# A change to a kernel

A Trainium2 kernel in raw Bass. Each change is traced through the code before it is run; then its result is given, and at the end why.

## The inputs

From the reference program:

~~~python
D_MODEL = 1024
BATCH = 1
SEQ = 1024
DEPTH = 1
MEM_LEN = 256
D_MIX = D_MODEL
GLA_WIDTH = D_MIX // 2
GLA_HEADS = 4
GLA_DV = GLA_WIDTH // GLA_HEADS
GLA_DK = GLA_DV // 2
GLA_KEY_WIDTH = GLA_HEADS * GLA_DK
GATE_RANK = 16
GATE_TAU = 16.0
CHUNK = 64
CONV_WIDTH = D_MIX - GLA_WIDTH
CONV_KERNEL = 31
IN_SIZES = (GLA_KEY_WIDTH, GLA_KEY_WIDTH, GLA_WIDTH, GLA_WIDTH, GATE_RANK, GATE_RANK, 2 * CONV_WIDTH)
IN_WIDTH = sum(IN_SIZES)
XATTN_HEADS = 4
XATTN_DH = D_MODEL // XATTN_HEADS
N_EXPERTS = 32
TOP_K = 4
D_FF_EXPERT = D_MODEL
SWIGLU_ALPHA = 1.702
SWIGLU_LIMIT = 7.0
MOE_BLOCK = 128
RMS_EPS = 1e-6
LN_EPS = 1e-5
kernel_name = "hybrid_gla_conformer_moe_encoder"
_drawn_inputs = setup_inputs
def setup_inputs(seed: int = 0) -> dict:
    key = jax.random.key(seed)
    ks = jax.random.split(key, 32)
    f32 = jnp.float32
    nrm = lambda k, shape, s: jax.random.normal(k, shape, f32) * s
    L = DEPTH
    return {
        "x": nrm(ks[0], (BATCH, SEQ, D_MODEL), 1.0),
        "mem": nrm(ks[1], (BATCH, MEM_LEN, D_MODEL), 1.0),
        "norm_mix_g": 1.0 + nrm(ks[2], (L, D_MODEL), 0.02),
        "w_in": nrm(ks[3], (L, D_MODEL, IN_WIDTH), D_MODEL ** -0.5),
        "gate_w2_fwd": nrm(ks[4], (L, GATE_RANK, GLA_KEY_WIDTH), GATE_RANK ** -0.5),
        "gate_b_fwd": nrm(ks[5], (L, GLA_KEY_WIDTH), 0.1),
        "gate_w2_bwd": nrm(ks[6], (L, GATE_RANK, GLA_KEY_WIDTH), GATE_RANK ** -0.5),
        "gate_b_bwd": nrm(ks[7], (L, GLA_KEY_WIDTH), 0.1),
        "gla_norm_g": 1.0 + nrm(ks[8], (L, GLA_DV), 0.02),
        "conv_w": nrm(ks[9], (L, CONV_KERNEL, CONV_WIDTH), CONV_KERNEL ** -0.5),
        "conv_b": nrm(ks[10], (L, CONV_WIDTH), 0.02),
        "conv_ln_g": 1.0 + nrm(ks[11], (L, CONV_WIDTH), 0.02),
        "conv_ln_b": nrm(ks[12], (L, CONV_WIDTH), 0.02),
        "w_out": nrm(ks[13], (L, D_MIX, D_MODEL), D_MIX ** -0.5),
        "norm_xattn_g": 1.0 + nrm(ks[14], (L, D_MODEL), 0.02),
        "norm_mem_g": 1.0 + nrm(ks[15], (L, D_MODEL), 0.02),
        "xattn_wq": nrm(ks[16], (L, D_MODEL, D_MODEL), D_MODEL ** -0.5),
        "xattn_wk": nrm(ks[17], (L, D_MODEL, D_MODEL), D_MODEL ** -0.5),
        "xattn_wv": nrm(ks[18], (L, D_MODEL, D_MODEL), D_MODEL ** -0.5),
        "xattn_wo": nrm(ks[19], (L, D_MODEL, D_MODEL), D_MODEL ** -0.5),
        "norm_ffn_g": 1.0 + nrm(ks[20], (L, D_MODEL), 0.02),
        "router_w": nrm(ks[21], (L, D_MODEL, N_EXPERTS), D_MODEL ** -0.5),
        "router_b": nrm(ks[22], (L, N_EXPERTS), 0.01),
        "exp_w_up": nrm(ks[23], (L, N_EXPERTS, D_MODEL, 2 * D_FF_EXPERT), D_MODEL ** -0.5),
        "exp_b_up": nrm(ks[24], (L, N_EXPERTS, 2 * D_FF_EXPERT), 0.02),
        "exp_w_down": nrm(ks[25], (L, N_EXPERTS, D_FF_EXPERT, D_MODEL), D_FF_EXPERT ** -0.5),
        "exp_b_down": nrm(ks[26], (L, N_EXPERTS, D_MODEL), 0.02),
        "final_norm_g": 1.0 + nrm(ks[27], (D_MODEL,), 0.02),
    }
def setup_inputs(seed=0):
    import zlib
    import numpy as np
    out = dict(_drawn_inputs(seed))
    spreads = {}
    factors = {'norm_xattn_g': 4.807,
     'norm_mem_g': 3.534,
     'exp_b_up': 5.799,
     'exp_b_down': 17.812,
     'final_norm_g': 9.719,
     'norm_ffn_g': 3.727,
     'router_b': 6.42}
    for name, (base, spread) in spreads.items():
        noise = np.random.default_rng([zlib.crc32(name.encode()), seed]).standard_normal(out[name].shape)
        drawn = base * np.exp(spread * noise) if base else spread * noise
        out[name] = __import__('jax').numpy.asarray(drawn.astype(out[name].dtype))
    for name, factor in factors.items():
        out[name] = (out[name] * factor).astype(out[name].dtype)
    return out
~~~

## The kernel

This version passes the check below. Parts that the changes do not touch are left out, as marked.

~~~python
from contextlib import ExitStack
import concourse.bass as bass
from concourse import mybir
F = mybir.dt.float32
FR = mybir.dt.float32r
BF = mybir.dt.bfloat16
I32 = mybir.dt.int32
U32 = mybir.dt.uint32
U8 = mybir.dt.uint8
ALU = mybir.AluOpType
ACT = mybir.ActivationFunctionType
X = mybir.AxisListType.X
P = 128
S = 1024
# ... lines 15 to 18 left out
GH, GDV, GDK = 4, 128, 64
# ... lines 20 to 29 left out
E = 32
TOPK = 4
# ... lines 32 to 39 left out
CAP = P + TAIL
NVIS = (S * TOPK + E * (CAP - 1)) // CAP
NV = NVIS + 3
# ... lines 43 to 48 left out
def build(nc, A):
    with ExitStack() as ctx:
# ... lines 51 to 55 left out
        assert arena is not None
# ... lines 57 to 112 left out
        before = sb("before", [P, P], F, 198)
# ... lines 114 to 167 left out
        usedb = sb("usedb", [P, 1], I32, 200.5)
# ... lines 169 to 173 left out
        NRAW, NSPL = 6, 4
        raw = [sb(f"raw{i}", [P, 4, 512], F, 8 * i if i < 4 else 32 + 8 * i) for i in range(NRAW)]
        whi = sb("whi", [P, NSPL, 4, 512], FR, 96)
        wlo = sb("wlo", [P, NSPL, 4, 512], FR, 32)
# ... lines 178 to 245 left out
        s_bsel, s_g, s_upr, s_sg, s_hid, s_ht, s_hhi, s_hlo = (
            sem(n) for n in ("bias_selector", "glu_clamped", "up_banks_read", "expert_sigmoid", "hidden",
                             "hidden_turned", "hidden_hi", "hidden_lo"))
        s_yev, s_yst = sem("rows_drained"), sem("rows_stored")
        s_low, s_tsum = sem("tail_low_part_copied"), sem("tail_parts_added")
# ... lines 251 to 303 left out
        w_up, w_dn = A["exp_w_up"][0], A["exp_w_down"][0]
# ... lines 305 to 307 left out
        def wait_lo(eng, t, c):
            eng.wait_ge(s_wlv, 12 * t + c - 3)
        def wait_raw(eng, t, c):
            eng.wait_ge(s_raw[chunk_slot(c, NRAW)], 16 * 12 // NRAW * t + 16 * ((c - 4) // NRAW + 1))
        def wait_multiplied(eng, t, c):
            eng.wait_ge(s_wmm, 12 * t + c - 3)
        block = ctx.enter_context(nc.Block())
        @block.sync
        def _(sp):
            sp.dma_start(mem_tm[:], mem_in).then_inc(norms["m"]["loaded"], 16)
            for i in range(4):
                sp.dma_start(xres[:, 2 * i:2 * i + 2, :], x_in[:, 2 * i:2 * i + 2, :]).then_inc(s_xld[i], 16)
            for g, (w, c0) in enumerate(chunks):
                if 2 <= g < N_IN + NR:
                    last = used[min(g, N_IN + 1) - 2]
                    sp.wait_ge(s_mm[last[0]], last[1])
                elif g >= NR:
                    sp.wait_ge(s_mm[used[g - NR][0]], used[g - NR][1])
                if g == g_out:
                    sp.wait_ge(s_ket, 8)
                if g == g_out + 1:
                    sp.wait_ge(s_op, 32)
                sp.dma_start(ring[:, slot_of[g]], w[:, c0:c0 + 256].rearrange("(k p) n -> p k n", p=P)
                             ).then_inc(s_ring[slot_of[g]], 16)
                if g == 18 + NR:
                    sp.wait_ge(s_const, 1)
                    fresh_rows = acc_dram[S:S + 2 * P, :].rearrange("(p b) (r c) -> p (b r) c", p=P, c=P)
                    sp.dma_start(fresh_rows, ones[:].unsqueeze(1).broadcast_to(
                        [P, fresh_rows.shape[1], P])).then_inc(s_xre, 16)
                    sp.wait_ge(s_oe, 2 * 16)
                    sp.dma_start(xres[:], x_in).then_inc(s_xre, 16)
# ... lines 339 to 348 stand in the diff
                    j = c - 8
                    w, e, col = w_dn, e_dn, 512 * (j // 2)
                src = w[bass.ds(e, 1), 512 * (j % 2):512 * (j % 2 + 1), col:col + 512]
                sp.dma_start(raw[chunk_slot(c, NRAW)][:], src.rearrange("e (k p) n -> p (e k) n", p=P)
                             ).then_inc(s_raw[chunk_slot(c, NRAW)], 16)
# ... lines 354 to 360 stand in the diff
            for t in range(TT):
                sp.wait_ge(s_bdr, 2 * (t + 1))
                sp.dma_start(acc_dram[P * t:P * (t + 1), :], xres[:, t, :]).then_inc(s_acc, 16)
            sp.wait_ge(s_acc, 16 * TT)
            for c in range(8, 4 + NRAW):
                load_chunk(0, c, e0, None, fresh=True)
            for c in range(4 + NRAW, 12):
# ... lines 368 to 383 stand in the diff
            for t in range(TT):
                sp.wait_ge(s_fo, t + 1)
                sp.dma_start(out_v[:, t, :], fo[:, t, :]).then_inc(s_out, 16)
            sp.wait_ge(s_out, 16 * TT)
        @block.gpsimd
        def _(pool):
            nc.gpsimd.memset(ones[:], 1.0).then_inc(s_const, 1)
            nc.gpsimd.memset(W2[:], 0.0).then_inc(s_w2z, 1)
            pool.wait_ge(s_const, 1)
            nc.gpsimd.affine_select(out=ident[:], in_=ones[:], compare_op=ALU.is_equal, fill=0.0, base=0,
                                    pattern=[[-1, P]], channel_multiplier=1).then_inc(s_const, 1)
            nc.gpsimd.affine_select(out=before[:], in_=ones[:], compare_op=ALU.is_gt, fill=0.0, base=0,
                                    pattern=[[1, P]], channel_multiplier=-1).then_inc(s_const, 1)
            nc.gpsimd.iota(xor[:], pattern=[[1, 32]], base=0, channel_multiplier=0).then_inc(s_const, 1)
            nc.gpsimd.iota(mtmp[:].bitcast(I32), pattern=[[0, 32]], base=0, channel_multiplier=1).then_inc(s_const, 1)
            nc.gpsimd.iota(pid[:], pattern=[[P, 8]], base=1, channel_multiplier=1,
                           allow_small_or_imprecise_dtypes=True).then_inc(s_const, 1)
            nc.gpsimd.iota(iot[:], pattern=[[1, P]], base=0, channel_multiplier=0,
# ... lines 402 to 405 left out
            def w_out_lo(c):
                pool.wait_ge(s_dhi, N_IN + c + 1)
                slot = slot_of[g_out + c]
                nc.gpsimd.tensor_tensor(ringL[:, slot], ring[:, slot], wuH[c % 2][:].bitcast(F), ALU.subtract
# ... lines 410 to 429 left out
            for rows in (b1, b2):
                part(nc.gpsimd.tensor_tensor(bstage[rows, :], bstage[rows, :], bup[rows, :], ALU.subtract))
            for rows in (b1, b2):
                part(nc.gpsimd.tensor_copy(bup[rows, :], bstage[rows, :]))
            part(nc.gpsimd.tensor_tensor(bstage[b2, :], bstage[b2, :], bup[b2, :], ALU.subtract))
            part(nc.gpsimd.tensor_copy(bup[b2, :], bstage[b2, :]))
            pool.wait_ge(s_gx, 1)
            part(nc.gpsimd.tensor_tensor(bdn3[b1, :], bdn[b1, :], bdn3[b1, :].bitcast(F), ALU.subtract))
# ... lines 438 to 443 left out
                if not isinstance(t, int):
                    nc.gpsimd.tensor_tensor(vt[:, 3, 1:2], pmod[:, 0:1], pmod[:, 1:2], ALU.mult)
            def gather():
                for b, rows in ((0, P), (1, TAIL)):
                    nc.gpsimd.indirect_dma_start(xs[0:rows, b, :], None, h3_dram,
                                                 bass.IndirectOffsetOnAxis(ap=idxc[0:rows, b:b + 1], axis=0)
                                                 ).then_inc(s_xsl, 16)
            def scatter(t, first=False):
                if not first:
                    pool.wait_ge(s_yev, 4 * t + 8)
                    pool.wait_ge(s_yst, 32 * t + 32)
                pool.wait_ge(s_tab, 1)
                nc.gpsimd.tensor_copy(idxs[:], TS[:, bass.ds(2 * t, 2)]).then_inc(s_six, 1)
                pool.wait_ge(s_acc, 16 * TT)
                pool.wait_ge(s_six, 1 if first else t + 2)
                nc.gpsimd.tensor_tensor(vt[:, 3, 0:1], pmod[:, 0:1], pmod[:, 1:2], ALU.subtract)
                for b, rows in ((0, P), (1, TAIL)):
                    nc.gpsimd.indirect_dma_start(acc_dram, bass.IndirectOffsetOnAxis(ap=idxs[0:rows, b:b + 1], axis=0),
# ... lines 462 to 468 stand in the diff
            nc.gpsimd.memset(glu[:], 0.0).then_inc(s_ybz, 1)
            nc.gpsimd.memset(hid[:], 0.0).then_inc(s_ybz, 1)
            pool.wait_ge(s_xt, 1)
            index_columns(1)
            gather()
            pool.wait_ge(s_xt, 2)
            index_columns(2)
# ... lines 476 to 487 stand in the diff
            act.dma_start(gmb[:], A["norm_mix_g"][0].partition_broadcast(P)).then_inc(s_gain, 16)
            act.dma_start(W2[0:RANK, 0, :], A["gate_w2_fwd"][0]).then_inc(s_par, 16)
            act.dma_start(W2[RANK:2 * RANK, 1, :], A["gate_w2_bwd"][0]).then_inc(s_par, 16)
            for row, name, n in ((GM, "norm_mem_g", 8),
                                 (ZB, "gate_b_fwd", 2), (ZB + 2, "gate_b_bwd", 2), (CB, "conv_b", 4),
                                 (LG_, "conv_ln_g", 4), (LB, "conv_ln_b", 4)):
                act.dma_start(PVr[row:row + n, :], A[name][0].rearrange("(k p) -> k p", p=P)).then_inc(s_par, 16)
            act.dma_start(CWr[:], A["conv_w"][0].rearrange("j (c p) -> (j c) p", p=P)).then_inc(s_par, 16)
            act.dma_start(ngb[:], A["gla_norm_g"][0].partition_broadcast(P)).then_inc(s_par, 16)
            def norm_stats(n, src, tiles):
                N = norms[n]
                for t in range(tiles):
                    if n == "m":
                        act.wait_ge(N["loaded"], 16)
                    elif n == "x":
                        act.wait_ge(s_xld[t // 2], 16)
                    elif n == "y":
                        act.wait_ge(s_dr["out"], 24 + t + 1)
# ... lines 506 to 810 left out
            def split_hi(t, c, first=False):
                wait_raw(act, t, c)
                if not first:
                    wait_multiplied(act, t, c - NSPL)
                nc.scalar.copy(whi[:, chunk_slot(c, NSPL), :], raw[chunk_slot(c, NRAW)][:]).then_inc(s_whi, 1)
            def has_tail(t):
                return act.value_load(VT[0:1, 1, bass.ds(t, 1)], min_val=0, max_val=1)
# ... lines 818 to 824 left out
            def tokens_hi(t):
                both = has_tail(t)
                with act.If(both >= 1):
# ... lines 828 to 830 left out
            def hidden_hi(t, both):
                with act.If(both >= 1):
                    turned_hi(s_ht, t, hhi, htl, True, s_hhi)
                with act.Else():
                    turned_hi(s_ht, t, hhi, htl, False, s_hhi)
            def no_low_part(count, place=2):
                nc.scalar.copy(smx[:, 1, place:place + 1], smx[:, 0, 0:1]).then_inc(s_low, count)
            def tail_low(t, c, i, tail):
                if not tail:
                    if i == 3:
                        no_low_part(4)
                    return
                wait_multiplied(act, t, c)
                if i < 2:
                    if not (isinstance(t, int) and t == 0):
                        act.wait_ge(s_g if i == 0 else s_upr, 2 * t)
                else:
                    act.wait_ge(s_g if i == 2 else s_upr, 2 * t + 1)
                nc.scalar.copy(low_up[0:TAIL, i % 2, :], PS[TAIL:P, 2 * (i % 2) + 1, :]).then_inc(s_low, 1)
            def expert_sigmoid(t, i, blocks):
# ... lines 851 to 860 stand in the diff
                with act.If(both >= 1):
                    main_rows()
                    nc.scalar.activation(low_dn[0:TAIL, i, :], PS[TAIL:P, 2 * i + 1, :], ACT.Identity,
                                         scale=row_gate[TAIL:P, bass.ds(2 * t - 1, 1)]).then_inc(s_low, 1)
                with act.Else():
                    main_rows()
                    if i == 1:
                        no_low_part(2, 3)
            for c in range(4, 8):
                split_hi(0, c, first=True)
# ... lines 871 to 877 stand in the diff
            both0 = has_tail(0)
            def first_visit(tail):
                blocks = 2 if tail else 1
                tail_low(0, 5, 0, tail)
                split_hi(0, 8)
                expert_sigmoid(0, 0, blocks)
                split_hi(0, 9)
                split_hi(0, 10)
                tail_low(0, 7, 1, tail)
                split_hi(0, 11)
                tail_low(0, 9, 2, tail)
                split_hi(1, 0)
                expert_sigmoid(0, 1, blocks)
                split_hi(1, 1)
                tail_low(0, 11, 3, tail)
                split_hi(1, 2)
            with act.If(both0 >= 1):
                first_visit(True)
            with act.Else():
                first_visit(False)
            no_low_part(2, 3)
            tokens_hi(1)
            hidden_hi(0, both0)
            def up_of_visit(t, tail):
                blocks = 2 if tail else 1
                tail_low(t, 1, 0, tail)
                split_hi(t, 5)
                expert_sigmoid(t, 0, blocks)
                split_hi(t, 6)
                tail_low(t, 3, 1, tail)
                split_hi(t, 7)
                split_hi(t, 8)
                tail_low(t, 5, 2, tail)
                split_hi(t, 9)
                expert_sigmoid(t, 1, blocks)
# ... lines 913 to 920 stand in the diff
                    with act.If(both >= 1):
                        up_of_visit(t, True)
                    with act.Else():
                        up_of_visit(t, False)
                    tokens_hi(t + 1)
                    split_hi(t + 1, 0)
                    drain_rows(t, 0, both_last)
                    split_hi(t + 1, 1)
# ... lines 929 to 934 stand in the diff
            nc.scalar.activation(smx[:, 0, 2:3], smx[:, 0, 0:1], ACT.Sqrt)
            for t in range(TT):
                act.wait_ge(s_sum[t // 2], 16)
                if t:
                    act.wait_ge(s_fa, t)
                nc.scalar.activation(sqs[:], xres[:, t, :], ACT.Square, accum_out=st8[:, 0, t:t + 1]
                                     ).then_inc(s_fa, 1)
                if t:
                    root_by_scalar(t - 1)
            root_by_scalar(TT - 1)
        @block.vector
        def _(dve):
            dve.wait_ge(s_const, 5)
            nc.vector.tensor_tensor(xor[:], xor[:], mtmp[:].bitcast(I32), ALU.bitwise_xor).then_inc(s_mask, 1)
            dve.wait_ge(s_mask, 1)
            nc.vector.tensor_scalar(xor[:], xor[:], 31, None, ALU.bitwise_and).then_inc(s_mask, 1)
            for l, s in enumerate(LEVELS[2:]):
                dve.wait_ge(s_mask, 2 * l + 2)
# ... lines 953 to 1003 left out
            def x_lo(t):
                cols = slice(P * t, P * (t + 1))
                for b in range(2):
                    dve.wait_ge(s_xh, 2 * t + b + 1)
                    pieces = ((0, 4),) if b == 0 else ((4, 6), (6, 8))
                    for k0, k1 in pieces:
                        dst = xL[0][:, k0:k1, cols] if k0 < 6 else xL[1][:, :, cols]
                        turned = PS[:, 2 * (t % 4) + b, P * (k0 - 4 * b):P * (k1 - 4 * b)]
                        ins = nc.vector.tensor_tensor(dst, turned.rearrange("p (k c) -> p k c", c=P),
                                                      xH[:, k0:k1, cols].bitcast(F), ALU.subtract)
# ... lines 1014 to 1016 left out
            def w_in_lo(c):
                dve.wait_ge(s_dhi, c + 1)
                nc.vector.tensor_tensor(wiL[:, slot_of[c]], ring[:, slot_of[c]], wiH[c % 2][:].bitcast(F),
                                        ALU.subtract).then_inc(s_wil, 1)
# ... lines 1021 to 1074 left out
            def y_lo(i):
                dve.wait_ge(s_yh, 2 - i)
                two = slice(2 * i, 2 * i + 2)
                nc.vector.tensor_tensor(yL[:, two, :], yT[:, two, :], yH[i][:].bitcast(F), ALU.subtract
# ... lines 1079 to 1092 left out
            def cumulated(p):
                dve.wait_ge(s_zln, 2 * (p + 1))
                nc.vector.tensor_tensor(EX[:], EX[:], KQ[:], ALU.subtract).then_inc(s_la, 1)
# ... lines 1096 to 1107 left out
                nc.vector.tensor_tensor(Rb[:], EX[:, 1, :], Rb[:], ALU.subtract).then_inc(s_rb, 1)
# ... lines 1109 to 1111 left out
            def exponents(l):
# ... lines 1113 to 1117 left out
                nc.vector.tensor_tensor(K_[:, :, 0, :], bref, B_[:, :, 0, :], ALU.subtract)
                nc.vector.tensor_tensor(K_[:, :, 1, :], rref, R_[:, :, 1, :], ALU.subtract).then_inc(s_sub, 1)
                nc.vector.tensor_tensor(Q_[:, :, 0, :], R_[:, :, 0, :], rref, ALU.subtract)
                nc.vector.tensor_tensor(Q_[:, :, 1, :], B_[:, :, 1, :], bref, ALU.subtract).then_inc(s_sub, 1)
            def exponents_to_ends():
                nc.vector.tensor_tensor(wins(EX[:, 0, :]), tot(0), wins(Bf[:]), ALU.subtract).then_inc(s_sub, 1)
                nc.vector.tensor_tensor(wins(EX[:, 1, :]), tot(1), wins(Rb[:]), ALU.subtract).then_inc(s_sub, 1)
# ... lines 1125 to 1151 left out
            def states(p, first, last):
                for n in range(first, last):
# ... lines 1154 to 1214 left out
            nc.vector.tensor_tensor(ringL[:, slot], ring[:, slot], wuH[0][:].bitcast(F), ALU.subtract
# ... lines 1216 to 1225 left out
            half = TT * GH // 2
            for b in range(2):
                hs = slice(half * b, half * (b + 1))
                nc.vector.tensor_tensor(og[:, hs], og[:, hs], st8[:, 3, hs].unsqueeze(2).broadcast_to([P, half, P]),
# ... lines 1230 to 1241 left out
            for b in range(2):
                for c in range(CT):
                    dve.wait_ge(s_ae, CT * b + c + 1)
                    cols = slice(512 * b, 512 * (b + 1))
                    nc.vector.tensor_tensor(aL[:, c, cols], PS[:, 2 * c + b, :], aH[:, c, cols].bitcast(F),
                                            ALU.subtract).then_inc(s_al, 1)
            dve.wait_ge(s_xre, 32)
            add_residual("out")
            def wq_lo(c):
                slot = slot_of[len(chunks) - 8 + c]
                dve.wait_ge(s_dhi, N_IN + 4 + c + 1)
                nc.vector.tensor_tensor(ringL[:, slot], ring[:, slot], wqH[c % 2][:].bitcast(F), ALU.subtract
                                        ).then_inc(s_dlv, 1)
            def hidden_states_lo(t):
                for b in range(2):
                    dve.wait_ge(s_hh, 2 * t + b + 1)
                    cols = slice(P * t, P * (t + 1))
                    nc.vector.tensor_tensor(hL[b][:, :, cols],
                                            PS[:, 2 * (t % 4) + b, :].rearrange("p (k c) -> p k c", k=4),
                                            hH[:, 4 * b:4 * b + 4, cols].bitcast(F), ALU.subtract
# ... lines 1262 to 1266 left out
            def wo_lo(c):
                dve.wait_ge(s_dhi, N_IN + 8 + c + 1)
                nc.vector.tensor_tensor(woL[c % 2][:], ring[:, slot_of[len(chunks) - 4 + c]], woH[c % 2][:].bitcast(F),
                                        ALU.subtract).then_inc(s_dlv, 1)
            def xout_lo(h):
                for b in range(4):
                    dve.wait_ge(s_ax, 4 * h + b + 1)
                    k, cols = 2 * h + b // 2, slice(512 * (b % 2), 512 * (b % 2 + 1))
                    nc.vector.tensor_tensor(oxL[:, k, cols], PS[:, 4 + b, :], oxH[:, k, cols].bitcast(F),
                                            ALU.subtract).then_inc(s_axl, 1)
# ... lines 1277 to 1329 left out
            def step(ins):
                nonlocal rt
                rt += 1
                ins.then_inc(s_rt, 1)
                dve.wait_ge(s_rt, rt)
            step(nc.vector.tensor_copy(IXf[:], IX[:]))
            step(nc.vector.tensor_tensor(Gt[:], MX[:, :, 0:TOPK], MX[:, :, 0:1].broadcast_to([P, TT, TOPK]),
                                         ALU.subtract))
# ... lines 1338 to 1356 left out
            pst, nvis, vend, vst, rows_end = (ex1[:, i, :] for i in range(5))
# ... lines 1358 to 1361 left out
            step(nc.vector.tensor_copy(nvis, exi[:, 1, :]))
            step(nc.vector.tensor_tensor_scan(out=vend, data0=ones[:, 0:E], data1=nvis, initial=0.0,
                                              op0=ALU.mult, op1=ALU.add))
            step(nc.vector.tensor_tensor(vst, vend, nvis, ALU.subtract))
            step(nc.vector.tensor_scalar(pst, vst, 2048.0, None, ALU.mult))
            step(nc.vector.scalar_tensor_tensor(out=rows_end, in0=vst, scalar=float(CAP), in1=PS[:, 7, 0:E],
                                                op0=ALU.mult, op1=ALU.add))
            dve.wait_ge(s_gx, 3)
            step(nc.vector.tensor_tensor(GD3[:, :, 2, :], GD[:], GD3[:, :, 0, :].bitcast(F), ALU.subtract))
            assert rt == RT_LO
            ve, vb, v2, v_edge = (vcol[:, i:i + 1] for i in range(4))
            step(nc.vector.tensor_scalar(vhot[:], vend, pid[:, 0:1], None, ALU.is_lt))
            step(nc.vector.tensor_reduce(ve, vhot[:], X, ALU.add))
            step(nc.vector.tensor_scalar(ve, ve, float(E - 1), None, ALU.min))
            step(nc.vector.tensor_scalar(vdiag[:, 0, :], ident[:, 0:NV], ve, None, ALU.mult))
            step(nc.vector.scalar_tensor_tensor(out=vhot[:], in0=iot[:, 0:E], scalar=ve, in1=rows_end,
                                                op0=ALU.is_equal, op1=ALU.mult))
            step(nc.vector.tensor_reduce(vb, vhot[:], X, ALU.add))
# ... lines 1380 to 1386 stand in the diff
            for k in range(TOPK):
                step(nc.vector.tensor_tensor(tA[:, :, k, :], OH[:, :, k, :], slot0[:], ALU.mult))
            dve.wait_ge(s_rk, 3)
            step(nc.vector.tensor_copy(VT[:].rearrange("p a v -> p (a v)"), PS[:, 5, 0:2 * NV]))
            assert rt == RT_VT
            step(nc.vector.tensor_scalar(pmi[:, 0:1], pmi[:, 0:1], E - 1, None, ALU.bitwise_and))
            step(nc.vector.tensor_copy(pmod[:, 0:1], pmi[:, 0:1]))
            step(nc.vector.tensor_scalar(EB[:], PS[:, 5, 0:NV], pmod[:, 0:1], None, ALU.is_equal))
            step(nc.vector.tensor_reduce(df[:, 0, :], tA.rearrange("p t k e -> p (t k) e"), X, ALU.add))
            step(nc.vector.tensor_copy(di[:, 0, :], df[:, 0, :]))
            step(nc.vector.tensor_scalar(di[:, 1, :], di[:, 0, :], 2047, None, ALU.bitwise_and))
            step(nc.vector.tensor_scalar(di[:, 2, :], di[:, 0, :], 11, None, ALU.arith_shift_right))
            step(nc.vector.tensor_copy(df[:, 0:2, :], di[:, 1:3, :]))
            step(nc.vector.tensor_scalar(di[:, 0, :], di[:, 1, :], 6, None, ALU.arith_shift_right))
            step(nc.vector.tensor_scalar(di[:, 1, :], di[:, 0, :], 11.0, None, ALU.mult))
            step(nc.vector.tensor_scalar(di[:, 0, :], di[:, 1, :], 5, None, ALU.arith_shift_right))
            step(nc.vector.tensor_copy(df[:, 2, :], di[:, 0, :]))
            step(nc.vector.scalar_tensor_tensor(out=df[:, 0, :], in0=df[:, 2, :], scalar=float(TAIL), in1=df[:, 0, :],
# ... lines 1405 to 1435 left out
            def lo_by_vector(t, c):
                dve.wait_ge(s_whi, 12 * t + c - 3)
                nc.vector.tensor_tensor(wlo[:, chunk_slot(c, NSPL), :], raw[chunk_slot(c, NRAW)][:],
                                        whi[:, chunk_slot(c, NSPL), :].bitcast(F), ALU.subtract
                                        ).then_inc(s_wlv, 1)
            def has_tail(t):
                return dve.value_load(VT[0:1, 1, bass.ds(t, 1)], min_val=0, max_val=1)
            def turned_lo(t, split, hi, lo, tl, tail, done):
                dve.wait_ge(split, t + 1)
                flat = lambda ap, i: ap[:, 4 * i:4 * i + 4, :].rearrange("p k c -> p (k c)")
                for i in range(2):
                    ins = nc.vector.tensor_tensor(flat(lo, i), PS[:, 4 + i, :], flat(hi, i).bitcast(F), ALU.subtract)
                if tail:
                    ins = nc.vector.tensor_tensor(tl[:, :, 1, :], PS[:, 6, :].rearrange("p (k c) -> p k c", c=TAIL),
                                                  tl[:, :, 0, :].bitcast(F), ALU.subtract)
                ins.then_inc(done, 1)
            def tokens_lo(t):
                both = has_tail(t)
                with dve.If(both >= 1):
# ... lines 1455 to 1457 left out
            def hidden_lo(t, both):
                with dve.If(both >= 1):
# ... lines 1460 to 1462 left out
            def tail_sum(t, i, dst):
                dve.wait_ge(s_low, 6 * t + i + 1)
# ... lines 1465 to 1469 left out
            def clamp_glu(t, c, i, tail, first=False):
                wait_multiplied(dve, t, c)
                if not first:
# ... lines 1473 to 1478 left out
                ins.then_inc(s_g, 1)
            def hidden(t, c, i, tail):
                cols = slice(512 * i, 512 * (i + 1))
                blocks = 2 if tail else 1
                wait_multiplied(dve, t, c)
                if not (isinstance(t, int) and t == 0):
                    dve.wait_ge(s_ht, t)
                ins = nc.vector.tensor_scalar(hid[:, 0, cols], PS[:, 2, :], LIMIT, -LIMIT, ALU.min, ALU.max)
                if tail:
                    tail_sum(t, 2 * i + 1, hid[0:TAIL, 1, cols])
                    dve.wait_ge(s_tsum, 4 * t + 2 * i + 2)
                    ins = nc.vector.tensor_scalar(hid[0:TAIL, 1, cols], hid[0:TAIL, 1, cols], LIMIT, -LIMIT,
                                                  ALU.min, ALU.max)
                elif i == 1:
                    nothing_to_add(s_tsum, 4)
                ins.then_inc(s_upr, 1)
                dve.wait_ge(s_sg, 2 * t + i + 1)
                nc.vector.tensor_tensor(glu[:, 0:blocks, :], glu[:, 0:blocks, :], sgm[:, 0:blocks, :],
                                        ALU.mult).then_inc(s_hid, 1)
                dve.wait_ge(s_hid, 4 * t + 2 * i + 1)
                dve.wait_ge(s_upr, 2 * t + i + 1)
# ... lines 1500 to 1509 stand in the diff
                                                       in1=low_dn[0:TAIL, i, :], op0=ALU.mult, op1=ALU.add
# ... lines 1511 to 1517 stand in the diff
                lo_by_vector(0, c)
            tokens_lo(0)
            both0 = has_tail(0)
            for c in (7, 8):
                lo_by_vector(0, c)
            dve.wait_ge(s_ybz, 3)
            def first_visit(tail):
                clamp_glu(0, 5, 0, tail, first=True)
                lo_by_vector(0, 9)
                lo_by_vector(0, 10)
                hidden(0, 7, 0, tail)
                lo_by_vector(0, 11)
                clamp_glu(0, 9, 1, tail)
                lo_by_vector(1, 0)
                lo_by_vector(1, 1)
                wait_multiplied(dve, 0, 11)
                bias_selector(1)
                hidden(0, 11, 1, tail)
            with dve.If(both0 >= 1):
                first_visit(True)
            with dve.Else():
                first_visit(False)
            lo_by_vector(1, 2)
            tokens_lo(1)
            hidden_lo(0, both0)
            def up_of_visit(t, tail):
                clamp_glu(t, 1, 0, tail)
                lo_by_vector(t, 5)
                lo_by_vector(t, 6)
                hidden(t, 3, 0, tail)
                lo_by_vector(t, 7)
                lo_by_vector(t, 8)
                clamp_glu(t, 5, 1, tail)
                lo_by_vector(t, 9)
                lo_by_vector(t, 10)
                wait_multiplied(dve, t, 7)
# ... lines 1554 to 1561 stand in the diff
                    with dve.If(both >= 1):
                        up_of_visit(t, True)
                    with dve.Else():
                        up_of_visit(t, False)
                    tokens_lo(t + 1)
                    lo_by_vector(t + 1, 0)
                    lo_by_vector(t + 1, 1)
# ... lines 1569 to 1574 stand in the diff
                dve.wait_ge(s_fi, t + 1)
                nc.vector.scalar_tensor_tensor(out=fo[:, t, :], in0=xres[:, t, :], scalar=st8[:, 3, t:t + 1],
                                               in1=fgb[:], op0=ALU.mult, op1=ALU.mult).then_inc(s_fo, 1)
            dve.wait_ge(s_ffg, 16)
            for t in range(TT):
                dve.wait_ge(s_fa, t + 1)
                nc.vector.tensor_scalar(st8[:, 1, t:t + 1], st8[:, 0, t:t + 1], 1.0 / D, RMS_EPS, ALU.mult,
                                        ALU.add).then_inc(s_fv, 1)
                if t:
                    final(t - 1)
            final(TT - 1)
        @block.tensor
        def _(pe):
            pe.wait_ge(s_const, 2)
            pe.wait_ge(s_par, 10 * 16)
            pe.transpose(PS[:, 6, 0:NPV], PVr[0:NPV, :], ident[0:NPV, 0:NPV]).then_inc(s_pvt, 1)
            pe.transpose(PS[:, 7, 0:TAPS * CT], CWr[:], ident[0:TAPS * CT, 0:TAPS * CT]).then_inc(s_pvt, 1)
            pe.wait_ge(s_pvc, 2)
            def norm_turn(n, tiles):
# ... lines 1594 to 1676 left out
            def scores(p, l):
# ... lines 1678 to 1681 left out
                else:
# ... lines 1683 to 1685 left out
                    elif l >= 2:
# ... lines 1687 to 1713 left out
            def updates(p, first, last):
                if first == 0:
                    pe.wait_ge(s_kev, 4 * (p + 1))
                for i in range(first, last):
# ... lines 1718 to 1937 left out
            def has_tail(t):
                return pe.value_load(VT[0:1, 1, bass.ds(t, 1)], min_val=0, max_val=1)
# ... lines 1940 to 1948 left out
            def turn_tokens(t, both):
                pe.wait_ge(s_xsl, 32 * (t + 1))
                with pe.If(both >= 1):
# ... lines 1952 to 1954 left out
            def turn_hidden(t, both):
                pe.wait_ge(s_hid, 4 * t + 4)
                pe.wait_ge(s_xlo, t + 2)
                with pe.If(both >= 1):
# ... lines 1959 to 1961 left out
            def products(i, tail, hi, lo, tl, k0, slot, begins, stop, bias=None):
                o, ot = PS[:, 2 * (i % 2), :], PS[:, 2 * (i % 2) + 1, :]
                for kk in range(4):
                    k = k0 + kk
                    wh, wl = whi[:, slot, kk, :], wlo[:, slot, kk, :]
                    first = begins and kk == 0
                    pe.matmul(o, hi[:, k, :], wh, start=first and bias is None, stop=False)
                    pe.matmul(o, hi[:, k, :], wl, start=False, stop=False)
                    ins = pe.matmul(o, lo[:, k, :], wh, start=False, stop=stop and kk == 3)
                    if tail:
                        both_parts = tl[:, k].rearrange("p a c -> p (a c)")
                        pe.matmul(ot, both_parts, wh, start=first, stop=False)
                        if first and bias is not None:
# ... lines 1975 to 1977 left out
            def up(t, both, c0):
                def all_groups(tail):
                    for i in range(4):
                        if i == 0:
                            if c0 == 0:
                                pe.wait_ge(s_yev, 4 * t)
                        elif i == 2:
                            pe.wait_ge(s_g, 2 * t + 1)
                        elif i == 3:
                            pe.wait_ge(s_upr, 2 * t + 1)
                        bias = bup[:, UPCOL[i]:UPCOL[i] + 512]
                        pe.matmul(PS[:, 2 * (i % 2), :], SEL[:], bias, start=True, stop=False)
                        for half in range(2):
                            c = c0 + 2 * i + half
                            wait_lo(pe, t, c)
                            products(i, tail, xhi, xlo, xtl, 4 * half, chunk_slot(c, NSPL), half == 0, half == 1, bias)
                pe.wait_ge(s_xlo, t + 1)
                pe.wait_ge(s_bsel, t + 1)
                with pe.If(both >= 1):
# ... lines 1997 to 2008 stand in the diff
                with pe.If(both >= 1):
# ... lines 2010 to 2016 stand in the diff
            pe.wait_ge(s_xlo, 1)
            both1 = has_tail(1)
            turn_tokens(1, both1)
            turn_hidden(0, both0)
            tail_now = pe.alloc_register()
# ... lines 2022 to 2029 stand in the diff
                    both_next = has_tail(t + 1)
                    pe.wait_ge(s_hlo, t)
                    turn_tokens(t + 1, both_next)
                    down(t, last)
                    turn_hidden(t, now)
# ... lines 2035 to 2040 stand in the diff
        "exp_b_up", "exp_w_down", "exp_b_down", "final_norm_g"]
def kernel(**inputs):
    import numpy as np
    from concourse import bacc
    from concourse.bass_utils import run_bass_kernel_spmd
    nc = bacc.Bacc("TRN2", target_bir_lowering=False, num_devices=1)
    arrays, aps = {}, {}
    for name in _INS:
        a = np.ascontiguousarray(inputs[name])
        arrays["in_" + name] = a
        aps[name] = nc.dram_tensor("in_" + name, a.shape, mybir.dt.from_np(a.dtype), kind="ExternalInput").ap()
    aps["out"] = nc.dram_tensor("out_y", (1, S, D), F, kind="ExternalOutput").ap()
    build(nc, aps)
    r = run_bass_kernel_spmd(nc, [arrays], core_ids=[0])
    return r.results[0]["out_y"]
~~~

## The check

Each version is built for the chip and then run in the instruction-level simulator with its race detector on. The run must end, and the outputs must be finite and agree with the reference within bounds. A version can fail by a data race, a semaphore race, a deadlock, NaN or inf, wrong values, a read of memory that it has not written, or a refusal by the build. The simulator fills memory that was never written with NaN and refuses most reads of bytes that still belong to an earlier tile.

## Change 1, to the kernel above

~~~diff
--- before.py
+++ after.py
@@ -339,10 +339,13 @@
             for t in range(TT):
                 sp.wait_ge(norms["z"]["scaled"], t + 1)
                 sp.dma_start(h3_dram[P * t:P * (t + 1), :], h3[:, t, :]).then_inc(s_h3s, 16)
-            def load_chunk(t, c, e_up, e_dn, fresh=False):
+            def load_chunk(t, c, e_up, e_dn, fresh=False, last=False):
                 if not fresh:
                     wait_lo(sp, t, c - NRAW)
-                if e_dn is None or c < 8:
+                if last:
+                    j = c - 15
+                    w, e, col = w_dn, e_dn, 512 * (j // 2)
+                elif e_dn is None or c < 8:
                     j = c - 4 if e_dn is None and c >= 4 else c
                     w, e, col = w_up, e_up, UPCOL[j // 2]
                 else:
@@ -354,7 +357,7 @@
             def expert(t):
                 return sp.value_load(VT[0:1, 0, bass.ds(t, 1)], min_val=0, max_val=E - 1)
             sp.wait_ge(s_rt, RT_VT)
-            used_ = sp.value_load(usedb[0:1, 0:1], min_val=1, max_val=NVIS)
+            last_ = sp.value_load(usedb[0:1, 0:1], min_val=0, max_val=NVIS - 1)
             e0, e1 = expert(0), expert(1)
             for c in range(4, 8):
                 load_chunk(0, c, e0, None, fresh=True)
@@ -368,16 +371,19 @@
                 load_chunk(0, c, e0, None)
             for c in range(3):
                 load_chunk(1, c, e1, None)
-            with sp.Fori(1, NVIS + 1) as t:
-                with sp.If(t <= used_):
+            with sp.Fori(1, NVIS) as t:
+                with sp.If(t <= last_):
                     eu, ed, en = expert(t), expert(t - 1), expert(t + 1)
                     for c in range(3, 12):
                         load_chunk(t, c, eu, ed)
                     for c in range(3):
                         load_chunk(t + 1, c, en, ed)
-            wait_lo(sp, used_ + 1, 2)
+            e_last = expert(last_)
+            for c in range(15, 19):
+                load_chunk(last_, c, None, e_last, last=True)
+            wait_multiplied(sp, last_, 17)
             sp.dma_start(fgb[:], A["final_norm_g"].partition_broadcast(P)).then_inc(s_ffg, 16)
-            sp.wait_ge(s_yst, 32 * used_ + 32)
+            sp.wait_ge(s_yst, 32 * last_ + 64)
             sums = acc_dram[0:S, :].rearrange("(t p) d -> p t d", p=P)
             for i in range(4):
                 sp.dma_start(xres[:, 2 * i:2 * i + 2, :], sums[:, 2 * i:2 * i + 2, :]).then_inc(s_sum[i], 16)
@@ -462,7 +468,7 @@
                                                  yb[0:rows, b, :], None, compute_op=ALU.add).then_inc(s_yst, 16)
             pool.wait_ge(s_tab, 1)
             pool.wait_ge(s_h3s, 16 * TT)
-            used_ = pool.value_load(usedb[0:1, 0:1], min_val=1, max_val=NVIS)
+            last_ = pool.value_load(usedb[0:1, 0:1], min_val=0, max_val=NVIS - 1)
             index_columns(0)
             gather()
             nc.gpsimd.memset(yb[:], 0.0).then_inc(s_ybz, 1)
@@ -476,12 +482,13 @@
             gather()
             pool.wait_ge(s_ybz, 1)
             scatter(NV - 1, first=True)
-            with pool.Fori(1, NVIS + 1) as t:
-                with pool.If(t <= used_):
+            with pool.Fori(1, NVIS) as t:
+                with pool.If(t <= last_):
                     pool.wait_ge(s_xt, t + 2)
                     index_columns(t + 2)
                     gather()
                     scatter(t - 1)
+            scatter(last_)
         @block.scalar
         def _(act):
             act.wait_ge(s_w2z, 1)
@@ -851,10 +858,10 @@
                 act.wait_ge(s_g, 2 * t + i + 1)
                 nc.scalar.activation(sgm[:, 0:blocks, :], glu[:, 0:blocks, :], ACT.Sigmoid, scale=ALPHA
                                      ).then_inc(s_sg, 1)
-            def drain_rows(t, i, both):
+            def drain_rows(t, i, both, c0=9):
                 cols = slice(512 * i, 512 * (i + 1))
                 def main_rows():
-                    wait_multiplied(act, t, 9 + 2 * i)
+                    wait_multiplied(act, t, c0 + 2 * i)
                     act.wait_ge(s_yst, 32 * t)
                     nc.scalar.activation(yb[:, 0, cols], PS[:, 2 * i, :], ACT.Identity,
                                          scale=row_gate[:, bass.ds(2 * t - 2, 1)]).then_inc(s_yev, 1)
@@ -871,7 +878,7 @@
             for n in range(EARLY_BASE, 2 * TT):
                 base_rows(n)
             act.wait_ge(s_tab, 1)
-            used_ = act.value_load(usedb[0:1, 0:1], min_val=1, max_val=NVIS)
+            last_ = act.value_load(usedb[0:1, 0:1], min_val=0, max_val=NVIS - 1)
             nc.scalar.copy(smx[:, 0, 0:1], st8[:, 0, 0:1]).then_inc(s_yev, 2)
             nc.scalar.copy(smx[:, 0, 1:2], st8[:, 0, 0:1]).then_inc(s_yev, 2)
             tokens_hi(0)
@@ -913,8 +920,8 @@
                 split_hi(t, 10)
                 tail_low(t, 7, 3, tail)
                 split_hi(t, 11)
-            with act.Fori(1, NVIS + 1) as t:
-                with act.If(t <= used_):
+            with act.Fori(1, NVIS) as t:
+                with act.If(t <= last_):
                     both, both_last = has_tail(t), has_tail(t - 1)
                     split_hi(t, 3)
                     split_hi(t, 4)
@@ -929,6 +936,13 @@
                     drain_rows(t, 1, both_last)
                     hidden_hi(t, both)
                     split_hi(t + 1, 2)
+            both_last = has_tail(last_)
+            split_hi(last_, 15)
+            for c in range(16, 19):
+                wait_lo(act, last_, c - NSPL)
+                split_hi(last_, c, first=True)
+            drain_rows(last_ + 1, 0, both_last, c0=1)
+            drain_rows(last_ + 1, 1, both_last, c0=1)
             def root_by_scalar(t):
                 act.wait_ge(s_fv, t + 1)
                 nc.scalar.activation(st8[:, 2, t:t + 1], st8[:, 1, t:t + 1], ACT.Sqrt).then_inc(s_fr, 1)
@@ -1380,7 +1394,7 @@
             dve.wait_ge(s_rmi, 5)
             step(nc.vector.tensor_tensor(v2, vb, v_edge, ALU.is_gt))
             step(nc.vector.tensor_scalar(vdiag[:, 1, :], ident[:, 0:NV], v2, None, ALU.mult))
-            step(nc.vector.tensor_copy(usedb[:], vend[:, E - 1:E]))
+            step(nc.vector.tensor_scalar(usedb[:], vend[:, E - 1:E], 1.0, None, ALU.subtract))
             assert rt == RT_VD
             step(nc.vector.tensor_tensor(slot0[:], PS[:, 6, 0:TT * E].rearrange("p (t e) -> p t e", e=E),
                                          pst.unsqueeze(1).broadcast_to([P, TT, E]), ALU.add))
@@ -1500,10 +1514,10 @@
                 nc.vector.scalar_tensor_tensor(out=hid[:, 0:blocks, cols], in0=hid[:, 0:blocks, cols],
                                                scalar=1.0, in1=glu[:, 0:blocks, :], op0=ALU.add,
                                                op1=ALU.mult).then_inc(s_hid, 1)
-            def tail_rows(t, both):
+            def tail_rows(t, both, low=5):
                 with dve.If(both >= 1):
                     for i in range(2):
-                        dve.wait_ge(s_low, 6 * t + 5 + i)
+                        dve.wait_ge(s_low, 6 * t + low + i)
                         nc.vector.scalar_tensor_tensor(out=yb[0:TAIL, 1, 512 * i:512 * (i + 1)],
                                                        in0=PS[0:TAIL, 2 * i + 1, :],
                                                        scalar=row_gate[0:TAIL, bass.ds(2 * t - 1, 1)],
@@ -1511,7 +1525,7 @@
                                                        ).then_inc(s_yev, 1)
                 with dve.Else():
                     nothing_to_add(s_yev, 2)
-            used_ = dve.value_load(usedb[0:1, 0:1], min_val=1, max_val=NVIS)
+            last_ = dve.value_load(usedb[0:1, 0:1], min_val=0, max_val=NVIS - 1)
             bias_selector(0)
             dve.wait_ge(s_h3s, 16 * TT)
             for c in (4, 5, 6):
@@ -1554,8 +1568,8 @@
                 bias_selector(t + 1)
                 hidden(t, 7, 1, tail)
                 lo_by_vector(t, 11)
-            with dve.Fori(1, NVIS + 1) as t:
-                with dve.If(t <= used_):
+            with dve.Fori(1, NVIS) as t:
+                with dve.If(t <= last_):
                     both, both_last = has_tail(t), has_tail(t - 1)
                     lo_by_vector(t, 3)
                     lo_by_vector(t, 4)
@@ -1569,6 +1583,10 @@
                     tail_rows(t, both_last)
                     hidden_lo(t, both)
                     lo_by_vector(t + 1, 2)
+            both_last = has_tail(last_)
+            for c in range(15, 19):
+                lo_by_vector(last_, c)
+            tail_rows(last_ + 1, both_last, low=1)
             def final(t):
                 dve.wait_ge(s_fr, t + 1)
                 nc.vector.reciprocal(st8[:, 3, t:t + 1], st8[:, 2, t:t + 1]).then_inc(s_fi, 1)
@@ -1997,12 +2015,12 @@
                     all_groups(True)
                 with pe.Else():
                     all_groups(False)
-            def down(t, both):
+            def down(t, both, c0=8, read=2):
                 def all_groups(tail):
                     for i in range(2):
-                        pe.wait_ge(s_g if i == 0 else s_upr, 2 * t + 2)
+                        pe.wait_ge(s_g if i == 0 else s_upr, 2 * t + read)
                         for half in range(2):
-                            c = 8 + 2 * i + half
+                            c = c0 + 2 * i + half
                             wait_lo(pe, t, c)
                             products(i, tail, hhi, hlo, htl, 4 * half, chunk_slot(c, NSPL), half == 0, half == 1)
                 pe.wait_ge(s_hlo, t)
@@ -2010,7 +2028,7 @@
                     all_groups(True)
                 with pe.Else():
                     all_groups(False)
-            used_ = pe.value_load(usedb[0:1, 0:1], min_val=1, max_val=NVIS)
+            last_ = pe.value_load(usedb[0:1, 0:1], min_val=0, max_val=NVIS - 1)
             both0 = has_tail(0)
             turn_tokens(0, both0)
             up(0, both0, 4)
@@ -2022,8 +2040,8 @@
             tail_last = pe.alloc_register()
             pe.reg_mov(tail_last, both0)
             pe.reg_mov(tail_now, both1)
-            with pe.Fori(1, NVIS + 1) as t:
-                with pe.If(t <= used_):
+            with pe.Fori(1, NVIS) as t:
+                with pe.If(t <= last_):
                     now = pe.snap(tail_now, min_val=0, max_val=1)
                     last = pe.snap(tail_last, min_val=0, max_val=1)
                     up(t, now, 0)
@@ -2035,6 +2053,7 @@
                     pe.reg_mov(tail_last, now)
                     pe.reg_mov(tail_now, both_next)
                     pe.wait_ge(s_hlo, t)
+            down(last_ + 1, pe.snap(tail_last, min_val=0, max_val=1), c0=3, read=0)
 _INS = ["x", "mem", "norm_mix_g", "w_in", "gate_w2_fwd", "gate_b_fwd", "gate_w2_bwd", "gate_b_bwd",
         "gla_norm_g", "conv_w", "conv_b", "conv_ln_g", "conv_ln_b", "w_out", "norm_xattn_g", "norm_mem_g",
         "xattn_wq", "xattn_wk", "xattn_wv", "xattn_wo", "norm_ffn_g", "router_w", "router_b", "exp_w_up",
~~~

### Trace

1. Inventory, in diff order.
- SP `load_chunk`: new flag `last` with `j = c - 15` (buffers `raw`, semaphores `s_raw`, `s_wlv`).
- SP `used_` becomes `last_`, range 0..NVIS-1.
- SP loop runs to `last_`. New tail: loads 15..18, `wait_multiplied(sp, last_, 17)`, the `fgb` load, and `s_yst` at `32 * last_ + 64`.
- Pool: `last_`, a shorter loop, and `scatter(last_)` after it.
- ACT: `drain_rows` gains `c0`; shorter loop; tail of four splits and two drains.
- DVE: `usedb` is now `vend - 1`; `tail_rows` gains `low`; shorter loop; tail of four lo parts and `tail_rows`.
- PE: `down` gains `c0` and `read`; shorter loop; tail `down(last_ + 1, ..., c0=3, read=0)`.

2. The new bound. `usedb` = vend[E-1] - 1, written as int32 by `tensor_scalar`, still inside `step`, so `rt` counts the same. Let L = `last_`. Visit 0 lies outside the loop and trips 1..L run. The dropped trip L+1 held a useless `up(L+1)` and the needed down of visit L; the tails must supply the latter. `expert(last_)` and `has_tail(last_)` index columns at most NVIS-1 of NV = NVIS+3, which is in range.

3. Weight addresses. In the loop, c = 8..11 gives j = 0..3 and `w_dn` with `ed`. In the tail, c = 15..18 gives j = 0..3, with rows `512*(j%2)` and columns `512*(j//2)`. These are the same blocks, for expert(L).

4. Do the raw counts continue? Chunk (L,15) is (L+1,3). `wait_raw` at c=15 asks 32L + 16*(11//6+1) = 32L+32. At (L+1,3) it asks 32L+32 + 16*((-1)//6+1) = 32L+32. For c=16 both forms give 32L+48. The load of c waits for lo of c-6: chunks 9, 10, 11 and 12, all issued by the end of trip L (chunk 12 is `lo_by_vector(t + 1, 0)`). For L=0 they come from `first_visit`. Raw reuse is covered.

5. Are the `whi` slots free? Chunk 15 reuses the slot of chunk 11: `split_hi(last_, 15)` waits `s_wmm >= 12L+8`. Chunks 16..18 reuse the slots of 12..14, prefetched up weights that PE never multiplies now. Their only reader is `lo_by_vector`, and `wait_lo(act, last_, c - NSPL)` waits for exactly it (12L+9, 10, 11). The matching `wlo` rewrites follow through `s_whi`. No stale product or overwrite here.

6. The count of `s_wmm`. Its increment in `products` is on a left-out line, but the passing waits fix it. `clamp_glu(0, 5, ...)` waits 2 after chunks 4 and 5. `drain_rows(t, 0)` used 12t+9-3 = 12t+6, against 8 (visit 0) + 12(t-1) + 10 = 12t+6. So there is one increment per chunk multiplied. After trip L the value is 12L+8: 8 for L=0, 20 for L=1, 68 for L=5.

7. PE tail. `down(last_ + 1, c0=3)` multiplies c = 3..6 with `wait_lo` at 12L+12 up to 12L+15. DVE's `s_wlv` after chunk 18 is 12L+15, so these are met. Four more increments leave `s_wmm` at 12L+12. It is the last PE statement, and chunks 12..14 add nothing.

8. ACT drains. `wait_multiplied(act, L+1, 1 + 2*i)` asks 12L+10 and 12L+12: two chunks, then four. Both are met, confirming that the tail is counted without the three skipped chunks.

9. Can down overwrite banks 0..3 before they are drained? `read=0` asks `s_g` and `s_upr` for 2L+2, the final values. The previous drain has no direct `s_yev` wait here. However, down waits `s_hlo >= L+1`; DVE issues `hidden_lo(L)` after `tail_rows`, and it waits for the split that ACT issues after both `drain_rows`. ScalarE and VectorE queues are strict FIFO, though issue order alone is not a completion fence; drain and tail rows also signal `s_yev`. No certain fault comes from this place.

10. Row-drain counters. `s_low` after visit L is 6(L+1), so `6*(L+1) + 1 + i` is right with `low=1`. `s_yev` starts at 4 and gains 4 per drained visit, ending at 4L+8, what `scatter(last_)` asks. `s_yst` is 32(L+1) before that scatter, as `drain_rows(L+1)` and the scatter require, and 32L+64 after it, as SP requires. `s_six` in the tail asks L+2 after L+2 copies. All fit.

11. SP's new wait: `wait_multiplied(sp, last_, 17)` executes `s_wmm >= 12*L + 17 - 3` = 12L+14. Can `s_wmm` reach it? By step 7 its final value is 12L+12. For L=0 it is 14 wanted against 12; for L=1, 26 against 24; for L=5, 74 against 72. The removed wait was `wait_lo(sp, used_ + 1, 2)` on `s_wlv`, whose numbering includes the prefetched chunks. On `s_wlv` the threshold 12L+14 would be met by 12L+15, but the line waits on `s_wmm`, which lacks three counts.

12. Could something later on another engine raise it? PE has no instruction after `down`. ACT and DVE drain rows, then proceed to the final norm. SP stops before the `fgb` load, so `s_ffg` never reaches 16 and DVE blocks at `dve.wait_ge(s_ffg, 16)`. SP also never loads `xres`, so ACT blocks on `s_sum[0]`. No engine can release SP, for any L.

13. Weighing. Slot reuse, expert indices and drain counters fit. The bank handover of step 9 is at most schedule dependent. The SP wait exceeds the semaphore's final value by two on every schedule and every routing. The forecast is a hang at SP's wait before the final gain load.

Verdict before the run: it deadlocks (chance of passing: 3 in 100).

### Result

The version deadlocked.

~~~text
DeadlockException: Deadlock detected!
simulate(): machine quiescent with 7 timeline(s) still parked — deadlock:
  The program has branches, so an instruction said to be still to come may never run.
  Core 0: SP is stuck at I-597 (DMACopy, kernel.py:385): chunk_multiplied (Sem226) is 384 and must be >= 386. PE I-10307 (Matmult, kernel.py:1994) would have added 1, but PE has gone past it and it hasn't run.
  Core 0: PE is stuck at I-11441 (EventSemaphore, just after kernel.py:1988): barrier_Pool_Activation_PE_DVE_SP_release (Sem97) is 0 and must be >= 1. PL I-11448 (EventSemaphore) would add 4, but comes 1 instruction after I-11447, where PL is stuck.
  Core 0: DVE is stuck at I-4592 (EventSemaphore, just before kernel.py:1599): final_gain_loaded (Sem199) is 0 and must be >= 16. SP I-597 (DMACopy, kernel.py:385) would add 16, but SP is stuck at it.
  Core 0: ACT is stuck at I-2404 (Activation, kernel.py:954): sum_loaded0 (Sem247) is 0 and must be >= 16. SP I-603 (DMACopy, kernel.py:389) would add 16, but comes 2 instructions after I-597, where SP is stuck.
  Core 0: PL is stuck at I-11447 (EventSemaphore, just after kernel.py:467): barrier_Pool_Activation_PE_DVE_SP_gather (Sem96) is 1 and must be >= 4. ACT I-11438 (Drain, just after kernel.py:948) would add 1, but comes 24 instructions after I-2404, where ACT is stuck; 2 more instructions would add to it.
~~~

## Trying a fix

Step 11 found it: chunk_multiplied 384 against 386 is 12L+12 against 12L+14 at L=31. The final s_yst wait already follows both drains and their multiplications, so it can order the fgb load on a reachable count, also after tail reads the former wait covered.

~~~diff
--- before.py
+++ after.py
@@ -382,7 +382,6 @@
             for c in range(15, 19):
                 load_chunk(last_, c, None, e_last, last=True)
-            wait_multiplied(sp, last_, 17)
+            sp.wait_ge(s_yst, 32 * last_ + 64)
             sp.dma_start(fgb[:], A["final_norm_g"].partition_broadcast(P)).then_inc(s_ffg, 16)
-            sp.wait_ge(s_yst, 32 * last_ + 64)
             sums = acc_dram[0:S, :].rearrange("(t p) d -> p t d", p=P)
             for i in range(4):
~~~

Pool issues `scatter(last_)` without needing SP's final loads, so `s_yst` can reach 32L+64. That completion follows `s_yev`, hence ACT's drains, DVE's tail rows and all 12L+12 products; weights and tail buffers are free before `fgb` is written. DVE and ACT then receive `s_ffg` and `s_sum`. No count changes. The remaining risk is a race or wrong value in the final norm that the hang hid, which looks small. Chance of passing: 90 in 100.

The patched version passed the check.

The run confirms that the hang is gone and that no fault behind it shows in the simulator; the patched version was not run on a chip. The patch cures the fault but likely orders more than needed: the `fgb` load now also waits for the last drains and the last scatter. The count 12L+12 named before the run is of chunks multiplied, each of which takes several products. Keeping the wait in its place with 15 for 17 asks 12L+12, which is reached; no run tested that. Which bytes `fgb` shares is on left-out lines.

## Why change 1 failed

The rule comes from the code: a wait above the highest value that a semaphore reaches never ends. Before the change SP waited on `s_wlv`, which counts every chunk whose low part is made, prefetched ones included, so the chunk numbering and the count agreed. A chip would hang too, as the Trainium skill's page on debugging hangs lists unsatisfiable semaphore waits among the causes.

The trace in hindsight. The forecast was right. Steps 11 and 12 decided it, and they hold. Step 6 rested on a left-out increment in `products`, inferred from the printed waits; the message's final count agrees with it and with steps 7 and 8. Step 9 left the handover of banks 0 to 3 as at most schedule dependent. The patched version keeps those lines unchanged, and the simulator's race detector accepted them; that settles nothing about the chip.

To carry over. When a loop's last trip is replaced by a tail that skips some items, recount each semaphore's final value separately. Here `s_wlv` still counts prefetched chunks that `s_wmm` does not, so past the skipped chunks one chunk number cannot serve waits on both.
